# A change to a kernel

A Trainium2 kernel in raw Bass. Each change is traced through the code before it is run; then its result is given, and at the end why.

## The inputs

From the reference program:

~~~python
D_MODEL = 1024
BATCH = 1
SEQ = 256
DEPTH = 2
DEC_BATCH = 8
DEC_SEQ = 8
PAST_LEN = 256
PAGE_SIZE = 128
N_EVEN = (DEPTH + 1) // 2
N_ODD = DEPTH // 2
A_HEADS = 8
A_KV_HEADS = 2
A_HEAD_DIM = D_MODEL // 16
A_WIDTH = A_HEADS * A_HEAD_DIM
ROT_DIM = A_HEAD_DIM // 4
ROPE_THETA = 500000.0
IDX_HEADS = 4
IDX_DIM = A_HEAD_DIM
TOPK_MAX = 256
Q_BLOCK = 128
RET_HEADS = 4
RET_HEAD_DIM = D_MODEL // 8
RET_WIDTH = RET_HEADS * RET_HEAD_DIM
RET_THETA = 10000.0
RET_CHUNK = 128
D_RNN = D_MODEL
RG_BLOCKS = 8
RG_BLOCK_W = D_RNN // RG_BLOCKS
CONV_W = 4
RG_C = 8.0
D_FF = 128 * ((8 * D_MODEL // 3 + 127) // 128)
EPS = 1e-6
N_MOD = 9
EVEN_SIZES = (A_WIDTH, A_KV_HEADS * A_HEAD_DIM, A_KV_HEADS * A_HEAD_DIM, IDX_HEADS * IDX_DIM, IDX_HEADS, IDX_DIM,
              RET_WIDTH, RET_WIDTH, RET_WIDTH, RET_WIDTH)
P_EVEN = sum(EVEN_SIZES)
kernel_name = 'hybrid_dsa_retention_rglru_step'
~~~

The reference program's inputs, by name, type and shape:

~~~text
x_prompt: float32 [1, 256, 1024]
x_sample: float32 [8, 8, 1024]
cache_k: float32 [1, 20, 128, 2, 64]
cache_v: float32 [1, 20, 128, 2, 64]
cache_kidx: float32 [1, 20, 128, 64]
state_ret: float32 [1, 8, 4, 128, 128]
state_conv: float32 [1, 8, 3, 1024]
state_rglru: float32 [1, 8, 1024]
page_table: int32 [8, 2]
c_prompt: float32 [1, 1024]
c_sample: float32 [8, 1024]
w_ada: float32 [2, 1024, 9216]
b_ada: float32 [2, 9216]
g_pre: float32 [2, 3, 1024]
g_post: float32 [2, 3, 1024]
w_ffn_gate: float32 [2, 2, 1024, 2816]
w_ffn_up: float32 [2, 2, 1024, 2816]
w_ffn_down: float32 [2, 2, 2816, 1024]
w_in_even: float32 [1, 1024, 3140]
w_out_even: float32 [1, 1024, 1024]
w_in_odd: float32 [1, 1024, 2048]
w_out_odd: float32 [1, 1024, 1024]
conv_w: float32 [1, 4, 1024]
conv_b: float32 [1, 1024]
w_rg_a: float32 [1, 8, 128, 128]
b_rg_a: float32 [1, 1024]
w_rg_x: float32 [1, 8, 128, 128]
b_rg_x: float32 [1, 1024]
rg_lambda: float32 [1, 1024]
~~~

## The kernel

This version passes the check below. Parts that the changes do not touch are left out, as marked.

~~~python
from contextlib import ExitStack
import numpy as np
import concourse.bass as bass
from concourse import mybir
P = 128
F32 = mybir.dt.float32
F32R = mybir.dt.float32r
I32 = mybir.dt.int32
ALU = mybir.AluOpType
ACT = mybir.ActivationFunctionType
AX = mybir.AxisListType.X
D = 1024
# ... lines 13 to 36 left out
TOPK_P = 64
TOPK_S = 66
KEYS_S = PAST + STOK
PAD_S = -TOPK_S % 8
NEG, TAKEN, WINS = -1.0e30, -3.0e38, 3.0e38
LN_G = [float(np.log1p(-(2.0 ** (-5.0 - h)))) for h in range(RH)]
CDEC_P = [float(np.exp(np.float32(128 * g))) for g in LN_G]
CDEC_S = [float(np.exp(np.float32(NT * g))) for g in LN_G]
CONVW = 4
XW = (PTOK + 3) + NB * (NT + 3)
GELU_SCALE = 2.0 * float(np.sqrt(2.0 / np.pi))
B_Q, B_K, B_QI, B_KI = 0, 4, 5, 7
B_V, B_WI = 8, 9
B_RQK = 10
B_RV, B_RG = 18, 22
EVEN_BLOCKS, EVEN_SLOTS = 25, 26
EVEN_IN_TILES = EVEN_SLOTS // 2
HALF_TILE = 1024 + 8
def even_slot(b):
    if b == 9:
        return B_RV
    return b if b < B_RV else b + 1
OUT_TILES = KC // 2
ODD_IN_TILES = KC
W_BASE = {}
_n = 0
for _stage, _count in (("gate0", FC), ("down0", 2 * KC), ("even_in", EVEN_IN_TILES),
                       ("even_out", OUT_TILES), ("gate1", FC), ("down1", 2 * KC),
                       ("gate2", FC), ("down2", 2 * KC), ("odd_in", ODD_IN_TILES),
                       ("odd_out", OUT_TILES), ("gate3", FC), ("down3", 2 * KC)):
    W_BASE[_stage] = _n
    _n += _count
W_TILES = _n
# ... lines 70 to 75 stand in the diff
LENT = 8
ADA_PLAN += [("attention", h, LENT) for h in range(RH - 1)]
ADA_PLAN += [("attention", RH - 1, LENT // 2), ("attention", RH, LENT // 2)]
ADA_PLAN += into("gate1", 2)
ADA_PLAN += [("gate1", 9, 6)]
ADA_PLAN += into("gate2", 2)
ADA_PLAN += [("gate2", 9, 6)]
ADA_PLAN += into("odd_in", 2)
ADA_PLAN += [("odd_tail", 9, 6), ("odd_tail", 12, 3), ("odd_tail", 15, 5)]
ADA_PLAN += into("gate3")
ADA_PIECES = {}
_n = 0
for _stage, _at, _count in ADA_PLAN:
    ADA_PIECES[_stage, _at] = range(_n, _n + _count)
    _n += _count
assert _n == KC * A_UNITS, _n
def pieces_of(stage):
    return [p for (s, _), ps_ in ADA_PIECES.items() if s == stage for p in ps_]
def at_pieces(stage, i):
    return ADA_PIECES.get((stage, i), ())
ADA_TURNS = {("gate0", 8): [2], ("gate0", 16): [3], ("down0", 2): [4],
             ("attention", 0): [5, 6, 7, 8, 9], ("gate1", 0): [10], ("gate1", 13): [11], ("gate2", 0): [12],
             ("gate2", 13): [13], ("odd_tail", 0): [14], ("odd_out", 0): [15, 16], ("gate3", 0): [17]}
A_ROWS = 6
FRONT_OWN = 5
def turns(stage, i):
    return ADA_TURNS.get((stage, i), ()) if isinstance(i, int) else ()
EXTRA_STAGES = ("even_in", "gate1", "gate2", "odd_in", "gate3")
EXTRA_AT = {p: (stage, q) for stage in EXTRA_STAGES for q, p in enumerate(ADA_PIECES[stage, "root"])}
A_RANK = {p: r for r, p in enumerate(p for p in range(KC * A_UNITS)
                                     if p not in EXTRA_AT and p not in set(pieces_of("attention")))}
A_HELD = {r: p for p, r in A_RANK.items()}
EVEN_OUT_ORDER = [4, 5, 6, 7, 0, 1, 2, 3]
# ... lines 109 to 111 left out
TN = 107
TC = (0, TN, TOK - TN)
NTC = len(TC)
WIDE = 64
class Steps:
    def __init__(self, eng, sem):
        self.eng, self.sem, self.n = eng, sem, 0
    def did(self, ins):
        ins.then_inc(self.sem, 1)
        self.n += 1
        return self.n
    def wait(self, at=None):
        self.eng.wait_ge(self.sem, self.n if at is None else at)
# ... lines 125 to 136 left out
def build(nc, t):
    with ExitStack() as ctx:
        sems = {}
        def sem(name):
            if name not in sems:
                sems[name] = ctx.enter_context(nc.semaphore(name))
            return sems[name]
# ... lines 144 to 161 left out
        ex_xn = rb("ex_xn", [P, EXTRA, 4 * ADA_COLS])
# ... lines 163 to 190 left out
        rms3 = sb("rms3", [TN, NTC])
        ry3 = sb("ry3", [TN, NTC])
        rx3 = sb("rx3", [TN, NTC])
        s3 = sb("s3", [TN, NTC])
        mean_x = sb("mean_x", [TN, NTC])
# ... lines 196 to 209 left out
        ps = ctx.enter_context(nc.psum_tensor("ps", [P, 8, 512], F32))
# ... lines 211 to 214 left out
        def moment_buffers(name, pb):
            return {"xf_sum": pb("xf_sum_" + name, [P, TOK])[:, :], "ff_sum": pb("ff_sum_" + name, [P, TOK])[:, :],
                    "xf": pb("xf_" + name, [P, TOK])[:, :], "ff": pb("ff_" + name, [P, 2, TOK])[:, :, :]}
        def sums_of(stage):
            return sums_down if stage.startswith("down") else sums_out
# ... lines 220 to 228 left out
        ex_out = pb("ex_out", [P, EXTRA, 4 * ADA_COLS])
# ... lines 230 to 279 left out
        b0 = pb("b0", [P, KC, 1])
        h0 = pb("h0", [P, KC, NB])
        tails = pb("tails", [P, KC, NCOND, 3])
        tah = pb("tah", [P, KC, NB])
        hlast = pb("hlast", [P, KC, NCOND])
        stack.close()
        gtmp = f
        w_landed = [[sem(f"w_landed{s}{h}") for h in range(2)] for s in range(2)]
        w_high = sem("w_high")
        w_split = sem("w_split")
        w_used = sem("w_used")
        fr_row, fr_sel, fr_mod = sem("fr_row"), sem("fr_sel"), sem("fr_mod")
        a_landed = [sem(f"a_landed{s}") for s in range(A_SLOTS)]
        ex_landed = [sem(f"ex_landed{q}") for q in range(EXTRA)]
        piece_landed = [sem(f"piece_landed{s}") for s in range(LENT)]
        a_used = sem("a_used")
        row_ready = sem("row_ready")
        c_zero = sem("c_zero")
        sel_done = sem("sel_done")
        mod_ready = sem("mod_ready")
        coef_ready = sem("coef_ready")
        sil_ready = sem("sil_ready")
        gu_free = sem("gu_free")
        mid_high = sem("mid_high")
        mid_ready = sem("mid_ready")
        half_used = sem("half_used")
        sq_ready = sem("sq_ready")
        f_copied = sem("f_copied")
        y_evac = sem("y_evac")
        stat_done, rms_ready, rstd_ready = sem("stat_done"), sem("rms_ready"), sem("rstd_ready")
        r_ready = sem("r_ready")
        f_whole = sem("f_whole")
        y_grown, y_sum, y_added = sem("y_grown"), sem("y_sum"), sem("y_added")
# ... lines 313 to 318 stand in the diff
        xr_ready = sem("xr_ready")
        xmod_ready, scaled_s = sem("xmod_ready"), sem("scaled_s")
        xn_high = sem("xn_high")
        xn_ready = sem("xn_ready")
        const_in, sel_in, bada_in = sem("const_in"), sem("sel_in"), sem("bada_in")
        x_in = [sem(f"x_in{h}") for h in range(2)]
        sqx_added = sem("sqx_added")
        c_in, c_silu = sem("c_in"), sem("c_silu")
        sp_e, sp_x, sp_done = sem("sp_e"), sem("sp_x"), sem("sp_done")
        late_in = sem("late_in")
        out_done = sem("out_done")
        dve_step = sem("dve_step")
        act_step = sem("act_step")
        SUB = {"down0": 0, "even_out": 1, "down1": 2, "down2": 3, "odd_out": 4, "down3": 5}
        PREP = {"gate0": 0, "even_in": 1, "even_out": 2, "gate1": 3, "gate2": 4, "odd_in": 5,
                "odd_out": 6, "gate3": 7}
        PNORM = {"gate0": 0, "even_in": 1, "gate1": 2, "gate2": 3, "odd_in": 4, "gate3": 5}
        def scale_at(sub, k):
            return CH_L * (sub // 3) + (3 * (sub % 3) + 1) * KC + k
        def shift_at(sub, k):
            return CH_L * (sub // 3) + (3 * (sub % 3)) * KC + k
        def gate_at(sub, k):
            return CH_L * (sub // 3) + (3 * (sub % 3) + 2) * KC + k
        def halves(width):
            return slice(0, 1024), slice(1024, width)
        def down_loops(eng, ff, body):
            if ff < N_FFN - 1:
                for i in range(KC // 2 - 1):
                    body(i)
            else:
                with eng.Fori(0, KC // 2 - 1) as i:
                    body(i)
            body(KC // 2 - 1, True)
        def gate_loops(eng, ff, body):
            body(0, True)
            if ff < N_FFN - 1:
                for i in range(1, HFC):
                    body(i)
            else:
# ... lines 358 to 363 stand in the diff
        def y_stat(stage):
            return 2 * SUB[stage] + 2
        def per_sample(ap2):
            return ap2.unsqueeze(2).to_broadcast([P, NB, NT])
        def tokens(ap2):
            return ap2.rearrange("p (b t) -> p b t", b=NB)
        p_evac = sem("p_evac")
        rope_mm, crossed = sem("rope_mm"), sem("crossed")
        rope_done = sem("rope_done")
        perm_in, rope_in = sem("perm_in"), sem("rope_in")
        even_in_dma, even_const = sem("even_in_dma"), sem("even_const")
        PB = 4
        vw_tr, vw_ready = sem("vw_tr"), sem("vw_ready")
        qiz_ready, wis_mm, wis_ready = sem("qiz_ready"), sem("wis_mm"), sem("wis_ready")
        ix_row = sem("ix_row")
        ix_done = sem("ix_done")
        relu_ready = sem("relu_ready")
        relu_used = sem("relu_used")
        weighed, ixs_done, bias_ready = sem("weighed"), sem("ixs_done"), sem("bias_ready")
        tr_k, tr_v = sem("tr_k"), sem("tr_v")
        kt_ready, vt_ready = sem("kt_ready"), sem("vt_ready")
        att_done, am_ready = sem("att_done"), sem("am_ready")
        kv_done, s1_ready = sem("kv_done"), sem("s1_ready")
        qd_ready, vm_ready = sem("qd_ready"), sem("vm_ready")
        st_landed, o_done, osq_ready = [sem("st_landed0"), sem("st_landed1")], sem("o_done"), sem("osq_ready")
        xs_done, xs_ready = sem("xs_done"), sem("xs_ready")
        kvs_done, st_ready, s2_ready = sem("kvs_done"), sem("st_ready"), sem("s2_ready")
        st_stored = sem("st_stored")
        ostat_done, ovar_ready = sem("ostat_done"), sem("ovar_ready")
        orec_ready, orstd_ready = sem("orec_ready"), sem("orstd_ready")
        o_ready = sem("o_ready")
        rep_done, rep_ready = sem("rep_done"), sem("rep_ready")
        lg_done, lg_ready, exp_ready, pr_ready = sem("lg_done"), sem("lg_ready"), sem("exp_ready"), sem("pr_ready")
# ... lines 397 to 417 left out
        def lent(q):
            cols = slice(1024 * (q % 2), 1024 * (q % 2 + 1))
# ... lines 420 to 432 left out
        def boundary(gp, stage, loaded=0):
            ada_load(gp, ADA_PIECES[stage, "spread"][loaded:])
# ... lines 435 to 440 left out
        def residual(gp, stage, k):
            gp.wait_ge(f_grown, EARLY * (PNORM[stage] - 1) + k + 1)
            gp.tensor_tensor(x[:, k, :], x[:, k, :], f[:, k, :], ALU.add).then_inc(x_early, 1)
        def extra_load(gp, stage):
# ... lines 445 to 449 left out
            for q, p in enumerate(ADA_PIECES[stage, "root"]):
                gp.dma_start(extra_slot(stage, q), row(t["ada"], p - 2 * KC)).then_inc(ex_landed[q], 16)
        def load_x(eng, h):
            half = slice(h * KC // 2, (h + 1) * KC // 2)
# ... lines 454 to 469 left out
        def samples(gp, stage, k):
# ... lines 471 to 475 left out
            gp.tensor_tensor(fs, fs, per_sample(modT[:, shift_at(sub, k), 1:NCOND]), ALU.add).then_inc(xmod_ready, 1)
        def ada_load(gp, pieces):
            for p in pieces:
                r = A_RANK[p]
                gp.wait_ge(a_used, A_HELD[r - A_SLOTS] + 1)
# ... lines 481 to 506 left out
        def even_constants(sp_):
            sp_.wait_ge(w_used, CR + W_BASE["even_in"])
            sp_.wait_ge(moments_done, SUB["down0"] + 1)
# ... lines 510 to 523 left out
        def pe_even(pe, three_passes, w_half, two_tiles, ada_pieces, ada_transpose):
# ... lines 525 to 546 left out
            def index_prompt(qt, heads, bank):
                for x_, h in enumerate(heads):
                    rows = slice(HD * (h % 2), HD * (h % 2 + 1))
# ... lines 550 to 558 left out
            def index_samples(bh):
                for b4 in range(4):
                    b = 4 * bh + b4
                    rows = slice(32 * b4, 32 * (b4 + 1))
# ... lines 563 to 628 left out
            def inner(h):
# ... lines 630 to 638 left out
                for b in range(NB):
                    a, rows = b // 4, slice(32 * (b % 4), 32 * (b % 4 + 1))
# ... lines 641 to 651 left out
                for i in range(2):
                    own = slice(STOK * i, STOK * (i + 1))
# ... lines 654 to 661 left out
            def logits(u):
# ... lines 663 to 670 left out
                for g in range(NKV):
                    rows = slice(HD * g, HD * (g + 1))
# ... lines 673 to 676 left out
                    for b4 in range(4):
                        b = 4 * a + b4
                        out = slice(32 * b4, 32 * (b4 + 1))
# ... lines 680 to 696 left out
            def weigh(u):
# ... lines 698 to 708 left out
                else:
                    half = ps[:, 7, 256 * a:256 * (a + 1)].rearrange("p (b x) -> p b x", b=4)
                    for g in range(NKV):
                        rows = slice(HD * g, HD * (g + 1))
                        pe.matmul(half[rows, :, 32 * g:32 * (g + 1)], vtok[0:STOK, 2, rows],
                                  pt[0:STOK, 2, g, :].rearrange("p (b n) -> p b n", b=4), start=True, stop=False)
                    for b4 in range(4):
                        own = slice(32 * b4, 32 * (b4 + 1))
                        for c in range(2):
                            for g in range(NKV):
                                rows = slice(HD * g, HD * (g + 1))
# ... lines 720 to 726 left out
            for h in range(RH):
# ... lines 728 to 732 left out
                if h < RH - 1:
                    pe.wait_ge(lg_ready, 2 * h + 2)
                    ada_pieces("attention", h, slice(0, LENT // 2))
                weigh(2 * h)
                cross(h)
                if h < RH - 1:
                    ada_pieces("attention", h, slice(LENT // 2, LENT))
# ... lines 740 to 754 left out
            ada_pieces("attention", RH - 1)
            turn(N_PU)
            ada_pieces("attention", RH)
# ... lines 758 to 879 left out
        def dve_even(dve, steps, split_w, softplus_start, ada_bias):
            base = W_BASE["even_in"]
            def rotate_halves(b, par):
# ... lines 883 to 888 left out
                dve.tensor_tensor(src, src, rope_b[:, par, :], ALU.add).then_inc(rope_done, 1)
            def rotate(b, r, par, kind):
# ... lines 891 to 897 left out
                dve.tensor_tensor(src, rope_a[:, par, :], rope_b[:, par, :], ALU.add).then_inc(rope_done, 1)
# ... lines 899 to 904 left out
            def mask(work, bias):
# ... lines 906 to 908 left out
                dve.tensor_tensor(bias, bias, seen, ALU.add).then_inc(bias_ready, 1)
            def score(qt, x_, heads):
                nk = P * (qt + 1)
                dve.wait_ge(relu_ready, x_ + 1)
                for y_, h in enumerate(heads):
                    last = dve.scalar_tensor_tensor(scores[qt], relu[:, x_ % 2, nk * y_:nk * (y_ + 1)],
                                                    wi_tok[:, qt, h:h + 1], bias_p[:, qt, 0:nk] if h == 0
                                                    else scores[qt], ALU.mult, ALU.add)
# ... lines 917 to 924 left out
            for b in range(0, EVEN_BLOCKS, 2):
# ... lines 926 to 936 left out
                if b == 8:
# ... lines 938 to 943 left out
                    for s in range(2):
                        rows = slice(HD * s, HD * (s + 1))
# ... lines 946 to 981 left out
                elif b == 22:
                    top(scores[1], 3)
                    dve.wait_ge(ixs_done, 1)
                    steps.did(dve.tensor_tensor(score_s[:, 0:KEYS_S], ps[0:STOK, 6, 0:KEYS_S], bias_s[:, :], ALU.add))
# ... lines 986 to 1001 left out
            def variance(h):
                dve.wait_ge(ostat_done, h + 1)
                dve.tensor_scalar(proj[:, RK[h], :], ps[:, 3, 0:TOK], EPS, None, ALU.add).then_inc(ovar_ready, 1)
# ... lines 1005 to 1007 left out
            def states(h):
                dve.wait_ge(kvs_done, h + 1)
                dve.wait_ge(st_landed[h % 2], 16 * (h // 2 + 1))
                for i in range(2):
                    last = dve.scalar_tensor_tensor(st_out[:, 4 * i:4 * i + 4, :], state_of(h)[:, 4 * i:4 * i + 4, :],
                                                    CDEC_S[h], ps[:, i, :].rearrange("p (b v) -> p b v", b=4),
                                                    ALU.mult, ALU.add)
                last.then_inc(st_ready, 1)
            def soft(u):
# ... lines 1017 to 1025 left out
                steps.did(dve.scalar_tensor_tensor(lg[:, u % 2, :, 0:nk], logit_banks(u), HD ** -0.5,
                                                   bias.unsqueeze(1).to_broadcast([P, NKV, nk]), ALU.mult, ALU.add))
# ... lines 1028 to 1038 left out
            def leave(u):
# ... lines 1040 to 1044 left out
                for g in range(NKV):
                    rows = slice(HD * g, HD * (g + 1))
# ... lines 1047 to 1055 left out
            for h in range(RH):
# ... lines 1057 to 1074 left out
                dve.scalar_tensor_tensor(s2[:, :], s1[:, :], CDEC_P[h], ps[:, 2, P:2 * P], ALU.mult, ALU.add)\
# ... lines 1076 to 1118 left out
        def odd_constants(sp_):
            sp_.wait_ge(w_used, CR + W_BASE["odd_in"])
            sp_.wait_ge(moments_done, SUB["down2"] + 1)
# ... lines 1122 to 1124 left out
        def gp_odd(gp):
            ada_load(gp, pieces_of("odd_tail"))
            ada_load(gp, ADA_PIECES["gate3", "spread"])
# ... lines 1128 to 1131 left out
        def pe_odd(pe, three_passes, w_half, two_tiles, ada_pieces, ada_transpose):
# ... lines 1133 to 1153 left out
            for q in range(4, 2 * KC):
# ... lines 1155 to 1157 left out
                ada_pieces("odd_tail", q)
# ... lines 1159 to 1263 left out
        def dve_odd(dve, steps, split_w, ada_bias):
# ... lines 1265 to 1271 left out
            def convolve(c):
                n = XW - CONVW + 1
                dve.wait_ge(taps_ready, c + 1)
                for tap in range(1, CONVW - 1):
                    if tap > 1:
                        steps.wait()
                    steps.did(dve.scalar_tensor_tensor(taps[:, c, :], xc[:, c, tap:tap + n], cw[:, c, tap:tap + 1],
                                                       taps[:, c, :], ALU.mult, ALU.add))
                steps.wait()
                wt = cw[:, c, CONVW - 1:CONVW]
                dve.scalar_tensor_tensor(conv[:, c, 0:PTOK], xc[:, c, 3:3 + PTOK], wt, taps[:, c, 0:PTOK],
                                         ALU.mult, ALU.add)
                dve.scalar_tensor_tensor(tokens(conv[:, c, PTOK:TOK]), seqs(c)[:, :, 3:3 + NT], wt,
                                         tokens_of(taps[:, c, :]), ALU.mult, ALU.add).then_inc(conv_ready, 1)
# ... lines 1286 to 1321 left out
            for c in range(KC):
# ... lines 1323 to 1326 left out
                dve.scalar_tensor_tensor(gtmp[:, c, :], conv[:, c, :], 1.0, gtmp[:, c, :], ALU.add, ALU.mult)\
# ... lines 1328 to 1342 left out
            steps.did(dve.tensor_tensor(first(ib), first(ib), tah[:, :, :], ALU.add))
            steps.wait()
            marks = {}
            def scan(c):
                marks[c] = steps.did(dve.tensor_tensor_scan(conv[:, c, :], ra[:, c, :], ib[:, c, :], 0.0,
                                                            ALU.mult, ALU.add))
# ... lines 1349 to 1385 left out
        def _(sp_):
# ... lines 1387 to 1429 left out
            def lent_loads():
                pieces = pieces_of("attention")
                for i, p in enumerate(pieces):
# ... lines 1433 to 1438 left out
                    else:
                        sp_.wait_ge(a_used, p - LENT + 1)
                    sp_.dma_start(lent(q), row(t["ada"], p - 2 * KC)).then_inc(piece_landed[q], 16)
                sp_.wait_ge(a_used, pieces[-1] + 1)
# ... lines 1443 to 1473 left out
        def _(pe):
# ... lines 1475 to 1494 left out
            def two_tiles(stage, signal_half=False, behind=2):
# ... lines 1496 to 1501 left out
                for y_, k in order:
                    if k == 0 and stage == "odd_out":
                        pe.wait_ge(o_evac, 2 * KC - 2 + 2 * y_)
                    if y_ == 0:
                        ada_pieces(stage, ("first", k))
# ... lines 1507 to 1516 left out
            def ada_pieces(stage, i, part=slice(None)):
                for p in at_pieces(stage, i)[part]:
                    u, k = divmod(p, KC)
                    if stage == "attention":
                        n = p - pieces_of(stage)[0]
                        pe.wait_ge(piece_landed[n % LENT], 16 * (n // LENT + 2))
                        part = lent(n % LENT)
                        out, cols = 4, slice(0, ADA_COLS)
                    elif p in EXTRA_AT:
                        q = EXTRA_AT[p][1]
                        pe.wait_ge(ex_landed[q], 16 * (EXTRA_STAGES.index(stage) + 1))
                        part = extra_slot(stage, q)
                    else:
                        r = A_RANK[p]
                        pe.wait_ge(a_landed[r % A_SLOTS], 16 * ((r - 2 * KC) // A_SLOTS + 1))
                        part = a_raw[:, r % A_SLOTS, :]
                    if stage != "attention":
                        if k == 0 and u >= 2:
                            pe.wait_ge(row_ready, u - 1)
                        out, cols = B_ADA[u % 2], slice(0, ADA_COLS)
                    for g in range(4):
                        last = pe.matmul(ps[32 * g:32 * (g + 1), out, cols], c32[:, k, :],
                                         part[:, ADA_COLS * g:ADA_COLS * (g + 1)],
                                         start=(k == 0), stop=(k == KC - 1))
                    last.then_inc(a_used, 1)
# ... lines 1542 to 1544 left out
            def front_sums(c):
                pe.wait_ge(piece_landed[c], 16)
                part = front_slot(c)
                for k in range(KC):
# ... lines 1549 to 1551 left out
                    if g == 3:
                        last.then_inc(a_used, 1)
# ... lines 1554 to 1616 left out
            def token_sums(bank, col, src, start, stop):
                for c, c0 in enumerate(TC):
                    at_ = WIDE * (col + c)
                    last = pe.matmul(ps[0:TN, bank, at_:at_ + WIDE], src[:, c0:c0 + TN], ones_d[:, 0:WIDE],
                                     start=(start and c == 0), stop=(stop and c == NTC - 1))
                return last
            def spread(s, r3, bank):
                pe.wait_ge(rstd_ready, s)
                for c, c0 in enumerate(TC):
                    last = pe.transpose(ps[:, bank, c0:c0 + TN], r3[:, c:c + 1].to_broadcast([TN, P]),
                                        ident[0:TN, 0:TN])
                last.then_inc(r_ready, 1)
            def stat_x(prep):
                for r in range(2):
                    pe.wait_ge(sqx_added, r + 1)
                    last = token_sums(B_YSUM, 0, sqx[:, r, :], r == 0, r == 1)
                last.then_inc(stat_done, 1)
            def stat_last(stage):
                def old(k):
                    pe.matmul(ps[:, PE_ADDS[k], 0:TOK], ident[:, :], x[:, k, :], start=True, stop=False)
                def grown(k):
                    pe.wait_ge(y_grown, k + 1 + k % 2)
                    pe.matmul(ps[:, PE_ADDS[k], 0:TOK], ident[:, :], f[:, k, :], start=False, stop=True).then_inc(y_sum, 1)
                pe.wait_ge(y_evac, CR + 8 * SUB[stage] + 7)
                token_sums(B_YSUM, 0, sqacc[:, :], True, False)
                pe.wait_ge(sq_ready, 8 * (SUB[stage] + 1))
                token_sums(B_YSUM, 0, sq2[:, 1, :], False, True).then_inc(stat_done, 1)
                pe.wait_ge(x_early, EARLY * 5)
                pe.wait_ge(x_ready, (KC - EARLY) * 5)
                pe.wait_ge(row_ready, A_UNITS)
                old(0)
                spread(y_stat(stage), ry3, B_RY)
                old(1)
                grown(0)
                old(3)
                grown(1)
                old(5)
                grown(3)
# ... lines 1655 to 1661 stand in the diff
                token_sums(B_YSUM, 0, sqacc[:, :], True, False)
                pe.wait_ge(sq_ready, q + 8)
# ... lines 1664 to 1682 stand in the diff
                def body(i, first=False):
                    if first:
                        if ff == 0:
                            return
                        pe.wait_ge(gu_free, CR + FC * ff)
                        two_tiles(stage)
                        ada_transpose(stage, 0)
                        return
                    for j in range(2):
                        n, p, s = W_BASE[stage] + 2 * i + j, FC * ff + 2 * i + j, (W_BASE[stage] + j) % 2
                        if ff < N_FFN - 1:
                            ada_pieces(stage, 2 * i + j)
                        pe.wait_ge(gu_free, CR + p - 1)
                        for b in range(2):
                            w_half(n, b)
                            for k in range(KC):
                                last = three_passes(ps[:, 2 * j + b, 0:TOK], s, (b * KC + k) * P,
                                                    xn_hi[:, k, :], xn_lo[:, k, :], k == 0, k == KC - 1)
                        last.then_inc(w_used, 1)
                        ada_transpose(stage, 2 * i + j)
                gate_loops(pe, ff, body)
            def down(ff):
                stage = f"down{ff}"
                pe.wait_ge(mid_ready, FC * (ff + 1) - 1)
                def body(i, end=False):
                    for m in range(2):
                        q = 8 * SUB[stage] + 2 * i + m
                        if ff < N_FFN - 1:
                            ada_pieces(stage, 2 * i + m)
                        pe.wait_ge(y_evac, CR + q - 1)
                        for h in range(2):
                            j = 2 * m + h
                            s, n = (W_BASE[stage] + j) % 2, W_BASE[stage] + 4 * i + j
# ... lines 1716 to 1729 left out
            def out_projection(stage):
                first, hi, lo = 2, xn_hi, xn_lo
                pe.wait_ge(y_evac, CR + 8 * SUB[stage])
# ... lines 1733 to 1738 left out
                for q in range(first, KC):
                    n, h = W_BASE[stage] + q // 2, q % 2
                    w_half(n, h)
                    if q >= 4:
                        pe.wait_ge(y_evac, CR + 8 * SUB[stage] + (q - 3 if q < 7 else 5))
# ... lines 1744 to 1754 left out
            pe_even(pe, three_passes, w_half, two_tiles, ada_pieces, ada_transpose)
# ... lines 1756 to 1763 left out
            pe_odd(pe, three_passes, w_half, two_tiles, ada_pieces, ada_transpose)
# ... lines 1765 to 1770 left out
        def _(act):
# ... lines 1772 to 1783 left out
            def ada_copy(*units):
                for u in units:
                    act.wait_ge(a_used, KC * (u + 1))
# ... lines 1787 to 1792 left out
            def root_y(stage):
                act.wait_ge(stat_done, SUB[stage] + 2)
                act.activation(rms3[:, :], ps[0:TN, B_YSUM, 0:WIDE * NTC:WIDE], ACT.Sqrt, bias=eps[0:TN, 0:1]).then_inc(rms_ready, 1)
            def root_front():
                act.wait_ge(stat_done, 1)
                act.activation(rms3[:, :], ps[0:TN, B_YSUM, 0:WIDE * NTC:WIDE], ACT.Sqrt, bias=eps[0:TN, 0:1]).then_inc(rms_ready, 1)
            def root_x(prep):
                act.wait_ge(mean_ready, PNORM[prep])
                act.activation(rms3[:, :], mean_x[:, :], ACT.Sqrt, bias=eps[0:TN, 0:1]).then_inc(rms_ready, 1)
            def roots(stage, prep):
                root_y(stage)
                square_f(stage, KC - 1)
                ahead(prep, (0,))
                root_x(prep)
                ahead(prep, (1,))
            def squares_x(prep):
# ... lines 1809 to 1819 left out
            def modulate(prep):
                sub = PNORM[prep]
# ... lines 1822 to 1824 left out
            def front_stage():
                def copied(c):
                    act.wait_ge(a_used, 2 * c + 2)
# ... lines 1828 to 1878 left out
            def square_f(stage, m):
                w, q = sums_of(stage), 8 * SUB[stage] + m
                act.wait_ge(f_whole, q + 1)
                if m >= 3:
                    act.wait_ge(ff_added, 6 * SUB[stage] + m - 2)
                act.activation(w["ff"][:, m % 2, :] if m else w["ff_sum"], f[:, m, :], ACT.Square).then_inc(ff_ready, 1)
            def gate_of(stage, m):
                return at(modT, gate_at(SUB[stage], 0) + m)
            def down(ff):
                stage = f"down{ff}"
                act.wait_ge(coef_ready, 2 * SUB[stage] + 2)
                def body(i, last=False):
                    for m in range(2):
# ... lines 1892 to 1903 left out
                        leave(stage, 8 * SUB[stage] + 2 * i + m, m, 2 * i + m)
                down_loops(act, ff, body)
            def out_projection(stage, done):
                for i in range(OUT_TILES):
                    n, q = W_BASE[stage] + i, 8 * SUB[stage] + 2 * i
# ... lines 1909 to 1916 left out
                    if i == 0:
                        act.wait_ge(coef_ready, 2 * SUB[stage] + 2)
# ... lines 1919 to 1965 left out
        def _(dve):
# ... lines 1967 to 1972 left out
            def ada_bias(stage, i):
                units = turns(stage, i)
                if units:
                    dve.wait_ge(sel_done, units[-1] + 1)
                for y_, u in enumerate(units):
                    dst, bias = modT[:, KC * u:KC * (u + 1), :], b_ada[:, KC * u:KC * (u + 1)]
                    if stage == "attention":
                        src = ps[:, B_MOD, 8 * y_ * NCOND:8 * (y_ + 1) * NCOND].rearrange("p (c g n) -> p c g n", c=2, g=4)
                    else:
                        src = ps[:, B_MOD, 2 * P * y_:2 * P * (y_ + 1)].rearrange("p (c g n) -> p c g n", c=2, g=4)
                        src = src[:, :, :, 0:NCOND]
                    dve.tensor_tensor(dst.rearrange("p (g c) n -> p c g n", g=4),
                                      src,
                                      bias.rearrange("p (g c) -> p c g", g=4).unsqueeze(3)
                                      .to_broadcast([P, 2, 4, NCOND]), ALU.add).then_inc(mod_ready, 1)
            def scale_factors(sub):
                dve.wait_ge(mod_ready, mod_units(sub, 1))
                m = modT[:, scale_at(sub, 0):scale_at(sub, KC), :]
                dve.scalar_tensor_tensor(m, m, 1.0, g_pre[:, sub, :].unsqueeze(2).to_broadcast([P, KC, NCOND]),
                                         ALU.add, ALU.mult).then_inc(coef_ready, 1)
                dve.wait_ge(coef_ready, 2 * sub + 1)
            def gate_factors(sub):
                dve.wait_ge(mod_ready, mod_units(sub, 2))
                m = modT[:, gate_at(sub, 0):gate_at(sub, KC), :]
                dve.scalar_tensor_tensor(m, m, 1.0 if sub % 3 == 1 else 0.5,
                                         g_post[:, sub, :].unsqueeze(2).to_broadcast([P, KC, NCOND]),
                                         ALU.mult, ALU.mult).then_inc(coef_ready, 1)
                dve.wait_ge(coef_ready, 2 * sub + 2)
            def mod_units(sub, which):
                return NMOD * (sub // 3) + 3 * (sub % 3) + which + 1
            def ahead(stage, only=(0, 1)):
                split_w(W_BASE[stage] + 1, (W_BASE[stage] + 1) % 2, only=only)
# ... lines 2005 to 2024 stand in the diff
                if k < EARLY:
                    grown_f.then_inc(f_grown, 1)
                else:
                    marks[k] = steps.did(grown_f)
            def add(k):
                steps.wait(marks[k])
                dve.tensor_tensor(x[:, k, :], x[:, k, :], f[:, k, :], ALU.add).then_inc(x_ready, 1)
            def normed(prep, stage=None):
                j, sub = PREP[prep], PNORM[prep]
                def low(k):
                    dve.wait_ge(xn_high, 8 * j + k + 1)
                    dve.tensor_tensor(xn_lo[:, k, :], f[:, k, :], xn_hi[:, k, :].bitcast(F32), ALU.subtract)\
                       .then_inc(xn_ready, 1)
                def scaled(k):
                    if k < EARLY:
                        dve.wait_ge(x_early, EARLY * (sub - 1) + k + 1)
                    else:
                        dve.wait_ge(x_ready, (KC - EARLY) * (sub - 1) + k - EARLY + 1)
                    dve.tensor_tensor(f[:, k, :], x[:, k, :], ps[:, B_RX, 0:TOK], ALU.mult).then_inc(xr_ready, 1)
                def samples(at_, op, k0, n):
                    fs = f[:, k0:k0 + n, PTOK:TOK].rearrange("p k (b t) -> p k b t", b=NB)
                    each = modT[:, at_(sub, k0):at_(sub, k0) + n, 1:NCOND].unsqueeze(3).to_broadcast([P, n, NB, NT])
                    return dve.tensor_tensor(fs, fs, each, op)
                def sample_scale(k0, n=1):
                    dve.wait_ge(xr_ready, 8 * sub + k0 + n)
                    steps.did(samples(scale_at, ALU.mult, k0, n))
                def sample_shift(k0, n=1):
                    steps.wait()
                    samples(shift_at, ALU.add, k0, n).then_inc(xmod_ready, n)
                def late_chunks():
                    scaled(2)
                    low(1)
                    residual(3)
                    scaled(3)
                    low(2)
                    dve.wait_ge(w_split, CR + 2 * W_BASE[prep] + 3)
                    ahead(prep, (1,))
                    residual(4)
                    scaled(4)
                    low(3)
                    for k in range(5, KC):
                        if k > 5:
                            grown(k)
                        residual(k)
                        scaled(k)
                        low(k - 1)
                    low(KC - 1)
                def residual(*ks):
                    for k in ks:
                        add(k)
# ... lines 2075 to 2086 stand in the diff
                sample_shift(0)
                scaled(1)
                sample_scale(1)
                sample_shift(1)
                low(0)
                late_chunks()
            def gate_up(ff):
                stage = f"gate{ff}"
                def body(i, first=False):
                    for j in range(2):
                        n, p = W_BASE[stage] + 2 * i + j, FC * ff + 2 * i + j
                        if first and j == 0:
                            split_w(n + 2, n % 2, only=(0,))
                        elif not first:
                            split_w(n + 1, (W_BASE[stage] + j + 1) % 2)
                        dve.wait_ge(sil_ready, p + 1)
                        dve.wait_ge(mid_high, CR + p - 1)
                        dve.tensor_tensor(hbuf[:, j, :], ps[:, 2 * j + 1, 0:TOK], sil[:, j, :], ALU.mult)\
                           .then_inc(gu_free, 1)
                        if first and j == 0:
                            split_w(n + 2, n % 2, only=(1,))
                        dve.wait_ge(mid_high, CR + p + 1)
                        dve.tensor_tensor(at(mid_lo, 2 * i + j), hbuf[:, j, :],
                                          at(mid_hi, 2 * i + j).bitcast(F32), ALU.subtract).then_inc(mid_ready, 1)
                        ada_bias(stage, 2 * i + j)
                    if ff == 1 and i == HFC - 3:
                        softplus()
                gate_loops(dve, ff, body)
            def leave(stage, q, b, m):
                dve.wait_ge(f_copied, q + 1)
                fs = dve.tensor_tensor(tokens(at(f, m)[:, PTOK:TOK]), tokens(ps[:, b, PTOK:TOK]),
                                       per_sample(at(modT, gate_at(SUB[stage], 0) + m)[:, 1:NCOND]), ALU.mult)
                if isinstance(m, int) and m == KC - 1:
# ... lines 2120 to 2122 left out
                dve.tensor_tensor(sqacc[:, :], sqacc[:, :], sq2[:, b, :], ALU.add).then_inc(y_evac, 1)
            def leave_with_moments(stage, b, m):
                w, q = sums_of(stage), 8 * SUB[stage] + m
                bank = OUT_BANKS[m] if stage in ("even_out", "odd_out") else b
                dve.wait_ge(f_copied, q + 1)
                dve.tensor_tensor(tokens(f[:, m, PTOK:TOK]), tokens(ps[:, bank, PTOK:TOK]),
                                  per_sample(modT[:, gate_at(SUB[stage], m), 1:NCOND]), ALU.mult).then_inc(f_whole, 1)
                if 0 < m < KC - 1:
                    dve.wait_ge(y_evac, CR + q)
                    dve.tensor_tensor(sqacc[:, :], sqacc[:, :], sq2[:, b, :], ALU.add).then_inc(y_evac, 1)
# ... lines 2133 to 2135 left out
                if m == 0:
                    dve.tensor_tensor(w["xf_sum"], x[:, m, :], f[:, m, :], ALU.mult).then_inc(xf_added, 1)
                    return
                xf = dve.tensor_tensor(w["xf"], x[:, m, :], f[:, m, :], ALU.mult)
                if m == KC - 1:
                    xf.then_inc(xf_ready, 1)
                    return
                steps.did(xf)
                steps.wait()
                dve.wait_ge(xf_added, 7 * SUB[stage] + m)
                dve.tensor_tensor(w["xf_sum"], w["xf_sum"], w["xf"], ALU.add).then_inc(xf_added, 1)
# ... lines 2147 to 2149 left out
            def add_ff(stage, m):
                w, q = sums_of(stage), 8 * SUB[stage] + m
# ... lines 2152 to 2154 left out
                if m > 1:
                    dve.wait_ge(ff_added, 6 * SUB[stage] + m - 1)
                dve.tensor_tensor(w["ff_sum"], w["ff_sum"], w["ff"][:, m % 2, :], ALU.add).then_inc(ff_added, 1)
            def down(ff):
                stage = f"down{ff}"
                gate_factors(SUB[stage])
                if ff == N_FFN - 1:
                    start_sum()
                def body(i, last=False):
                    for m in range(2):
# ... lines 2165 to 2176 left out
                        else:
                            leave(stage, 8 * SUB[stage] + 2 * i + m, m, 2 * i + m)
                        ada_bias(stage, 2 * i + m)
                down_loops(dve, ff, body)
            def out_projection(stage, done):
                gate_factors(SUB[stage])
# ... lines 2183 to 2201 left out
            def sum_squares():
                added = {}
                for k in range(2, KC):
# ... lines 2205 to 2208 left out
                    both = dve.tensor_tensor(sqx[:, r, :], sqx[:, r, :], sqx[:, k, :], ALU.add)
# ... lines 2210 to 2213 left out
            def front_stage():
                def scaled(k):
                    dve.tensor_tensor(f[:, k, :], x[:, k, :], ps[:, B_RY, 0:TOK], ALU.mult).then_inc(xr_ready, 1)
                def moved(c):
                    dve.wait_ge(fr_sel, c + 1)
                    own = ps[:, B_MOD, 2 * c * NCOND:2 * (c + 1) * NCOND]
                    dve.tensor_scalar(modT[:, shift_at(0, c), :], own[:, 0:NCOND], b_ada[:, shift_at(0, c):shift_at(0, c) + 1],
                                      None, ALU.add).then_inc(fr_mod, 1)
                    dve.scalar_tensor_tensor(modT[:, scale_at(0, c), :], own[:, NCOND:2 * NCOND], b_ada1[:, c:c + 1],
                                             g_pre[:, 0, c:c + 1].to_broadcast([P, NCOND]), ALU.add, ALU.mult)\
# ... lines 2224 to 2229 left out
                    dve.tensor_tensor(fs, fs, per_sample(modT[:, shift_at(0, c), 1:NCOND]), ALU.add)\
# ... lines 2231 to 2236 left out
                steps.did(dve.tensor_scalar(b_ada1[:, :], b_ada[:, scale_at(0, 0):scale_at(0, KC)], 1.0, None, ALU.add))
                invert(x_stat("gate0"), rx3)
                dve.tensor_copy(mean_x[:, :], ps[0:TN, B_YSUM, 0:WIDE * NTC:WIDE])
# ... lines 2240 to 2267 left out
            def softplus():
                u, w, s2_, acc = sp[1:]
                dve.wait_ge(sp_x, 1)
                steps.did(dve.tensor_scalar(s2_[:, :], u[:, :], 2.0, None, ALU.add))
# ... lines 2272 to 2280 left out
                for odd in range(17, 1, -2):
                    steps.did(dve.scalar_tensor_tensor(acc[:, :], acc[:, :], 1.0 / odd, s2_[:, :],
                                                       ALU.add, ALU.mult))
                    steps.wait()
                steps.did(dve.scalar_tensor_tensor(acc[:, :], acc[:, :], 1.0, u[:, :], ALU.add, ALU.mult))
                steps.did(dve.tensor_scalar(w[:, :], w[:, :], 0.0, None, ALU.max))
                steps.wait()
                steps.did(dve.scalar_tensor_tensor(acc[:, :], acc[:, :], 2.0, w[:, :], ALU.mult, ALU.add))
# ... lines 2289 to 2302 left out
            invert(y_stat("down0"), ry3)
# ... lines 2304 to 2306 left out
            invert(y_stat("even_out"), ry3)
# ... lines 2308 to 2311 left out
            invert(y_stat("down1"), ry3)
# ... lines 2313 to 2315 left out
            invert(y_stat("down2"), ry3)
# ... lines 2317 to 2319 left out
            invert(y_stat("odd_out"), ry3)
# ... lines 2321 to 2325 left out
            invert(y_stat("down3"), ry3)
            dve.wait_ge(r_ready, y_stat("down3"))
# ... lines 2328 to 2330 left out
            def add_out(k, grown):
                dve.wait_ge(y_grown, grown)
                dve.tensor_tensor(x[:, k, :], x[:, k, :], f[:, k, :], ALU.add).then_inc(x_ready, 1)
# ... lines 2334 to 2340 left out
            dve.wait_ge(f_whole, 8 * SUB["down3"] + 1)
# ... lines 2342 to 2344 left out
        def _(gp):
# ... lines 2346 to 2353 left out
            ada_load(gp, ADA_PIECES["gate1", 9])
            boundary(gp, "gate2")
            ada_load(gp, ADA_PIECES["gate2", 9])
            boundary(gp, "odd_in")
            gp_odd(gp)
            boundary(gp, "gate3", KC - EXTRA)
# ... lines 2360 to 2426 left out
    first = w[0, :, :, 0:2].reshape(KC, P, 2, KC, P)
# ... lines 2428 to 2495 left out
~~~

## The check

Each version is built for the chip and then run in the instruction-level simulator with its race detector on. The run must end, and the outputs must be finite and agree with the reference within bounds. A version can fail by a data race, a semaphore race, a deadlock, NaN or inf, wrong values, a read of memory that it has not written, or a refusal by the build. The simulator fills memory that was never written with NaN and refuses most reads of bytes that still belong to an earlier tile.

## Change 1, to the kernel above

~~~diff
--- before.py
+++ after.py
@@ -70,6 +70,7 @@
 ADA_PLAN = [("front", c, 2) for c in range(KC)]
 ADA_PLAN += [("gate0", c, 4) for c in (2, 7, 11, 15, 19)] + [("down0", 1, 4)]
 EXTRA = 4
+ROOTED = 3
 def into(stage, others=0):
     return [(stage, "root", EXTRA), (stage, "spread", KC - EXTRA + others)]
 ADA_PLAN += into("even_in")
@@ -313,6 +314,7 @@
         ff_ready, ff_added = sem("ff_ready"), sem("ff_added")
         xf_added, xf_ready = sem("xf_added"), sem("xf_ready")
         moments_done, mean_ready = sem("moments_done"), sem("mean_ready")
+        xf_moments = sem("xf_moments")
         x_ready = sem("x_ready")
         f_grown, x_early = sem("f_grown"), sem("x_early")
         sqx_ready = sem("sqx_ready")
@@ -358,6 +360,7 @@
                 with eng.Fori(1, HFC) as i:
                     body(i)
         B_YSUM, B_MOMENTS, B_RY, B_RX = 2, 3, 6, 5
+        XF_AT = 5
         OUT_BANKS = (0, 1, 2, 3, 0, 1, 2, 0)
         def x_stat(prep):
             return 2 * PNORM[prep] + 1
@@ -1655,7 +1658,7 @@
                 grown(5)
             def ff_sums(stage):
                 pe.wait_ge(ff_added, 6 * (SUB[stage] + 1))
-                token_sums(B_MOMENTS, NTC, sums_of(stage)["ff_sum"], True, False)
+                token_sums(B_MOMENTS, 0, sums_of(stage)["ff_sum"], True, False)
             def stats(stage, prep):
                 w, q = sums_of(stage), 8 * SUB[stage]
                 pe.wait_ge(y_evac, CR + q + 7)
@@ -1664,19 +1667,20 @@
                 token_sums(B_YSUM, 0, sq2[:, 1, :], False, True).then_inc(stat_done, 1)
                 if stage.startswith("down"):
                     pe.wait_ge(xf_added, 7 * (SUB[stage] + 1))
-                    token_sums(B_MOMENTS, 0, w["xf_sum"], False, False)
+                    token_sums(B_RX, XF_AT, w["xf_sum"], True, False)
                     spread(y_stat(stage), ry3, B_RY)
                 else:
                     ff_sums(stage)
                     pe.wait_ge(xf_added, 7 * (SUB[stage] + 1))
-                    token_sums(B_MOMENTS, 0, w["xf_sum"], False, False)
+                    token_sums(B_RX, XF_AT, w["xf_sum"], True, False)
                     spread(y_stat(stage), ry3, B_RY)
                 pe.wait_ge(xf_ready, SUB[stage] + 1)
-                token_sums(B_MOMENTS, 0, w["xf"], False, False)
+                token_sums(B_RX, XF_AT, w["xf"], False, True).then_inc(xf_moments, 1)
                 pe.wait_ge(ff_ready, q + 8)
-                token_sums(B_MOMENTS, NTC, w["ff"][:, 1, :], False, True).then_inc(moments_done, 1)
-                ada_pieces(prep, "root")
+                token_sums(B_MOMENTS, 0, w["ff"][:, 1, :], False, True).then_inc(moments_done, 1)
+                ada_pieces(prep, "root", slice(0, ROOTED))
                 spread(x_stat(prep), rx3, B_RX)
+                ada_pieces(prep, "root", slice(ROOTED, EXTRA))
                 ada_pieces(prep, "spread")
             def gate_up(ff):
                 stage = f"gate{ff}"
@@ -2005,20 +2009,24 @@
             def invert(s, r3):
                 dve.wait_ge(rms_ready, s)
                 dve.reciprocal(r3[:, :], rms3[:, :]).then_inc(rstd_ready, 1)
-            def mean_square(stage, prep):
-                m_xf, m_ff = ps[0:TN, B_MOMENTS, 0:WIDE * NTC:WIDE], ps[0:TN, B_MOMENTS, WIDE * NTC:2 * WIDE * NTC:WIDE]
-                p3 = ps[0:TN, B_MOMENTS, 512 - NTC:512]
-                dve.wait_ge(moments_done, SUB[stage] + 1)
+            def square_root(stage):
                 dve.wait_ge(rstd_ready, y_stat(stage))
-                steps.did(dve.tensor_tensor(s3[:, :], m_ff, ry3[:, :], ALU.mult))
-                steps.wait()
-                steps.did(dve.scalar_tensor_tensor(p3, m_xf, 2.0, s3[:, :], ALU.mult, ALU.add))
-                steps.wait()
-                steps.did(dve.tensor_tensor(p3, p3, ry3[:, :], ALU.mult))
+                steps.did(dve.tensor_tensor(s3[:, :], ry3[:, :], ry3[:, :], ALU.mult))
+            def old_and_cross(stage):
+                p3 = ps[0:TN, B_RX, 512 - NTC:512]
+                dve.wait_ge(xf_moments, SUB[stage] + 1)
+                steps.did(dve.scalar_tensor_tensor(p3, ps[0:TN, B_RX, WIDE * XF_AT:512:WIDE], 2.0, ry3[:, :],
+                                                   ALU.mult, ALU.mult))
                 steps.wait()
                 steps.did(dve.tensor_tensor(p3, p3, mean_x[:, :], ALU.add))
+            def mean_square(stage):
+                p3, q3 = ps[0:TN, B_RX, 512 - NTC:512], ps[0:TN, B_MOMENTS, 512 - NTC:512]
+                dve.wait_ge(moments_done, SUB[stage] + 1)
+                steps.did(dve.tensor_tensor(q3, ps[0:TN, B_MOMENTS, 0:WIDE * NTC:WIDE], s3[:, :], ALU.mult))
                 steps.wait()
-                dve.tensor_scalar(mean_x[:, :], p3, 0.0, None, ALU.max).then_inc(mean_ready, 1)
+                steps.did(dve.tensor_tensor(q3, q3, p3, ALU.add))
+                steps.wait()
+                dve.tensor_scalar(mean_x[:, :], q3, 0.0, None, ALU.max).then_inc(mean_ready, 1)
             marks = {}
             def grow(k):
                 grown_f = dve.tensor_tensor(f[:, k, :], f[:, k, :], ps[:, B_RY, 0:TOK], ALU.mult)
@@ -2075,12 +2083,15 @@
                 def grown(*ks):
                     for k in ks:
                         grow(k)
+                square_root(stage)
                 dve.wait_ge(r_ready, y_stat(stage))
-                grown(0, 1, 2)
-                mean_square(stage, prep)
-                grown(3)
+                grown(0)
+                old_and_cross(stage)
+                grown(1)
+                mean_square(stage)
+                grown(2)
                 invert(x_stat(prep), rx3)
-                grown(4, 5)
+                grown(3, 4)
                 dve.wait_ge(r_ready, x_stat(prep))
                 scaled(0)
                 sample_scale(0)
~~~

### Trace

1. The hunks in order.
 - `ROOTED = 3` is added.
 - Semaphore `xf_moments` is added.
 - `XF_AT = 5` is added.
 - `ff_sums` moves its sums in bank 3 from column group `NTC` to group 0.
 - `stats` sends the xf sums to bank 5 (`B_RX`) at group 5, increments `xf_moments`, and splits the root pieces around the spread of `rx3`.
 - `mean_square` is divided into `square_root`, `old_and_cross` and `mean_square`, using `p3` in bank 5 and `q3` in bank 3.
 - The tail of `normed` reorders the calls: `grown(0)`, `grown(1)`, `grown(2)`, `grown(3, 4)`, with `square_root` ahead of them and `old_and_cross` and `mean_square` between them.

2. Column arithmetic. `TN` is 107, and the third chunk starts at `TOK - TN`. Bases are `WIDE * (col + c)`: for `XF_AT` 5 they are 320, 384 and 448, and the last write ends at 512, inside the bank. The strided read `WIDE * XF_AT:512:WIDE` takes 320, 384 and 448, three elements to match `NTC`. The ff sums occupy 0 to 191 of bank 3, and the read `0:WIDE * NTC:WIDE` takes 0, 64 and 128. `p3` and `q3` are 509 to 511. In bank 5 those lie in the replicated tail of the third group, which nothing reads. The indices agree.

3. Accumulation bits. Can one group's start clear another's? In bank 5, `token_sums(B_RX, XF_AT, w["xf_sum"], True, False)` sets start only at c == 0. The Trainium skill's PSUM page says this clears the whole bank over the written quadrants, so c == 1 and 2 overwrite, and the following `w["xf"]` call with start False adds. Between them `spread(y_stat(stage), ry3, B_RY)` writes bank 6 only. Bank 3 now holds one group, started by `ff_sum` and finished by `w["ff"]`. Both groups are sound.

4. Bank 5 between engines. Could `spread(x_stat(prep), rx3, B_RX)` meet DVE still working on `p3`? The spread waits on `rstd_ready`, incremented by `invert(x_stat(prep), rx3)`. That waits on `rms_ready` from ACT's `root_x`, which waits on `mean_ready`, which is incremented by the last operation of `mean_square`, after `p3` has been read and `steps.wait()` passed. In the other direction, `old_and_cross` waits `xf_moments` at `SUB[stage] + 1`, one increment per stage, from the final xf matmul. That chain closes it. Which other uses bank 5 has (the values of `B_MOD` and `B_ADA`) is in left-out lines.

5. Split root pieces. `at_pieces(stage, i)[part]` slices a range: 0:3 gives three pieces and 3:4 gives one, still k order 0, 1, 2, 3. Rebinding `part` in the loop does not affect the evaluated slice. The `a_used` order is the same, so the ring counts hold.

6. Same-engine dependencies on DVE. `s3` is written in `square_root` with `steps.did`, and the `steps.wait()` in `old_and_cross` waits for a higher count, covering it before `mean_square` reads it. The final `p3` add is counted, and the `steps.wait()` after the `q3` multiply covers it. `ry3` is covered by `dve.wait_ge(rstd_ready, y_stat(stage))`. These are ordered.

7. Operand legality. `steps.did(dve.tensor_tensor(q3, q3, p3, ALU.add))` takes `q3` from bank 3 and `p3` from bank 5, so both tensor inputs are in PSUM. The Trainium skill's PSUM page says a VectorE instruction may take at most one tensor input from PSUM, and that the second is read as zeros with no error on the chip. The removed code paired each PSUM input with `s3`, `ry3` or `mean_x` in SBUF. This new operand breaks a hardware rule. Either it is refused, or the mean square loses the old mean and the cross term. Whether the builder refuses it is not printed.

8. The chunks grown, run by hand. Before: `grown(0, 1, 2)`, `grown(3)`, `grown(4, 5)` gave 0 through 5. After: `grown(0)`, `grown(1)`, `grown(2)`, `grown(3, 4)` give 0 through 4. Is chunk 5 grown elsewhere? `late_chunks` is printed and unchanged: `for k in range(5, KC):` with `if k > 5: grown(k)`, then `residual(k)`. The trip k = 5 skips the grow, k = 6 grows 6, and the last trip k = 7 grows 7. `residual(3)` and `residual(4)` name their chunks without growing them. Nothing grows chunk 5.

9. What follows at k = 5? `residual(5)` calls `add(5)`, whose first line is `steps.wait(marks[k])`. `marks = {}` is made once, outside `normed`, and `marks[k]` is set only in `grow(k)` for k not below `EARLY`. Could an earlier entry stand in? On the first `normed` that follows a stage, no `grow(5)` has run; the front stage has its own functions, and the printed lines add no entry for 5. The lookup of key 5 therefore raises in Python while the DVE program is being constructed. If it did not raise, chunk 5 of the residual would be added without the factor in bank 6.

10. Could `EARLY` rescue it? DVE itself calls `residual(3)` and reads `marks[3]`, so `EARLY` is at most 3 and chunk 5 belongs to DVE. `add` reads `marks[5]` whatever `EARLY` is. The suspicion stands.

11. Weighing. The bank 5 layout, the accumulation groups and the semaphore counts hold up on the printed lines. Two faults remain. The missing `marks[5]` stops construction on every schedule, before any instruction runs. The add with two PSUM inputs is an illegal operand that would matter only after it. The forecast is a failure while the kernel is being built. Wrong values are the fallback, should the build somehow get through.

Verdict before the run: the build refuses it (chance of passing: 3 in 100).

### Result

The version was refused by the build.

~~~text
AssertionError: tensor_tensor: in0 and in1 cannot both be in PSUM; an instruction reads at most one non-scalar input from PSUM (copy one to SBUF first)
  line 1969, in build: @block.vector
  line 2315, in _: normed("even_in", "down0")
  line 2091, in normed: mean_square(stage)
  line 2027, in mean_square: steps.did(dve.tensor_tensor(q3, q3, p3, ALU.add))
~~~

## Trying a fix

Step 7 found it: the message's `in0` and `in1` are `q3` and `p3` at line 2027. The product belongs in SBUF, where `s3` is spent after its multiply. Steps 8 and 9 name a second fault, still hidden: chunk 5 needs its `grow`.

~~~diff
--- before.py
+++ after.py
@@ -2023,7 +2023,7 @@
                 p3, q3 = ps[0:TN, B_RX, 512 - NTC:512], ps[0:TN, B_MOMENTS, 512 - NTC:512]
                 dve.wait_ge(moments_done, SUB[stage] + 1)
-                steps.did(dve.tensor_tensor(q3, ps[0:TN, B_MOMENTS, 0:WIDE * NTC:WIDE], s3[:, :], ALU.mult))
+                steps.did(dve.tensor_tensor(s3[:, :], ps[0:TN, B_MOMENTS, 0:WIDE * NTC:WIDE], s3[:, :], ALU.mult))
                 steps.wait()
-                steps.did(dve.tensor_tensor(q3, q3, p3, ALU.add))
+                steps.did(dve.tensor_tensor(q3, s3[:, :], p3, ALU.add))
                 steps.wait()
                 dve.tensor_scalar(mean_x[:, :], q3, 0.0, None, ALU.max).then_inc(mean_ready, 1)
@@ -2092,5 +2092,5 @@
                 grown(2)
                 invert(x_stat(prep), rx3)
-                grown(3, 4)
+                grown(3, 4, 5)
                 dve.wait_ge(r_ready, x_stat(prep))
                 scaled(0)
~~~

The add now reads `s3` from SBUF and only `p3` from PSUM; the counted multiply and the existing `steps.wait()` order it, and no step count changes. `grown(3, 4, 5)` sets `marks[5]` before `residual(5)` and applies the factor once, since the loop grows only from 6. The remaining risk is a left-out user of bank 5 that meets the xf sums placed there. That chain looked closed on printed lines, so a pass is expected. Chance of passing: 86 in 100.

The patched version failed with a data race.

~~~text
RaceCondition: Single-core race (core 0)
WRITE(xn_lo) without proper synchronization with prior op READ(ex_xn) which is PE instruction #1817, but this WRITE is only synchronized with PE instructions through #1816.
Prior Instruction I-2904 :  PE Matmult wait:S[ex_landed3]>=16 out=[dt.float32@ps_set+3584:[[4096, 32], [1, 256]]] in=[dt.float32@ex_xn_set+3072:[[4096, 128], [1, 256]], dt.float32@c32_set+96:[[256, 128], [1, 32]]] start_tensor_calc=False stop_tensor_calc=False tile_size=(128, 32) tile_position=(0, 0) 
Current Instruction I-12429 : DVE TensorTensor wait:S[xn_high]>=10 out=[dt.float32r@xn_lo_set+320:[[2560, 128], [1, 320]]] in=[dt.float32@f_set+320:[[2560, 128], [1, 320]], dt.float32@xn_hi_set+320:[[2560, 128], [1, 320]]] op=AluOpType.subtract  update:S[xn_ready]++1
~~~

### A second try, on top of the first

The first fault is gone, and another that it hid now shows. The read is of `ex_xn` at 3072, which is slot 3 at 4 * 256 columns a slot, after `ex_landed3`. The write is `low(1)`, at 320 in `xn_lo`; the two tensors likely share bytes, as the message implies. Before change 1 every root piece preceded `spread(x_stat(prep), rx3, B_RX)`, so `dve.wait_ge(r_ready, x_stat(prep))` covered slot 3. Splitting at `ROOTED` put that piece after the spread, and `r_ready` no longer covers it. The repair must make DVE wait for the piece before `low(1)`. `a_used` rises once a piece in index order, so piece p needs p + 1. Moving the piece back would undo the split.

~~~diff
--- before.py
+++ after.py
@@ -2062,4 +2062,5 @@
                 def late_chunks():
                     scaled(2)
+                    dve.wait_ge(a_used, ADA_PIECES[prep, "root"][EXTRA - 1] + 1)
                     low(1)
                     residual(3)
~~~

For `even_in` the wait asks for 44, reached when the last matmul of piece 43 completes, so slot 3 is read before `low(1)` writes. The piece needs nothing from the later DVE lines: its landing was already awaited before the spread earlier, and its k is 3, so no `row_ready` wait arises. No deadlock is therefore expected. `low(0)` ran without a report. The remaining risk is another buffer that shares bytes with `ex_out` in left-out lines. Chance of passing: 87 in 100.

The patched version passed the check.

The run confirms the patch: the legal add, chunk 5's grow and the added wait pass together in the simulator (not run on a chip). It cures the reported faults and keeps the split, giving up DVE's freedom to reach `low(1)` before the last root piece. No run tested the grow alone. "no step count changes" holds for the add alone: `grow(5)` counts one step more. The second try's "its landing was already awaited before the spread" holds only for the order before change 1: in the patched version PE waits for `ex_landed[3]` after that spread. The shared bytes rest on left-out lines, as `likely` says. The wait stands in `normed` for every `prep`, while the report shows only `even_in`; whether the other stages need it rests on the left-out lines of `extra_slot`.

## Why change 1 failed

The rule is that a VectorE instruction takes at most one tensor input from PSUM; the Trainium skill's page "PSUM — Partial Sum Buffer" gives it, and the builder enforces it. The old lines kept to it: each instruction with two tensor inputs had one of them in SBUF.

The race in the first try's run falls under another rule: a signal shows only work issued ahead of its increment. Root pieces used to stand ahead of the spread that raises `r_ready`, so one wait covered them all.

On a chip. The build refuses this version, so no program exists and nothing reaches a chip.

The trace in hindsight. The forecast was right. Step 7 decided it, naming the exact add and its two PSUM inputs. Step 11 ranked it wrongly: "would matter only after it" is false, because `normed` calls `mean_square(stage)` before `late_chunks()`, where `add(5)` would look up `marks[5]`. The refusal therefore came first.

The second fault, from steps 8 to 10, is in the printed code, but the build stopped before it, so its failure was not run. The patched version does not have it.

Step 5 checked only the order of the pieces among themselves, not what the signal between them had covered. The first try's run showed the race that this missed, so step 11's "Two faults remain" was one short. The result also settles step 7's open doubt whether the builder refuses such an add. Step 4 left other uses of bank 5 to lines left out; the patched version ran without a report there.

To carry over. When a change puts a VectorE operand into PSUM, check that no instruction takes two tensor inputs from PSUM, be they in one bank or in two; a pointer scalar does not count. Then order several build-time faults by the sequence in which the builder's Python calls reach them. When work moves behind a signal, check again what every wait on that signal used to cover.
